# A change to a kernel

A Trainium2 kernel in raw Bass. Each change is traced through the code before it is run; then its result is given, and at the end why.

## The inputs

From the reference program:

~~~python
D_MODEL = 1024
BATCH = 1
SEQ = 256
DEPTH = 4
N_MIXERS = 3
HEAD_DIM = 64
PLE_DIM = 256
D_FF = 4 * D_MODEL
NORM_EPS = 1e-6
NEG_INF = -1e30
Q_BLOCK = 128
REL_BUCKETS = 32
REL_MAX_DIST = 128
REL_HEADS = D_MODEL // HEAD_DIM
DA_HEADS = D_MODEL // (2 * HEAD_DIM)
DA_IN = 3 * D_MODEL
NSA_HEADS = D_MODEL // HEAD_DIM
NSA_KV_GROUPS = 4
NSA_GROUP_SIZE = NSA_HEADS // NSA_KV_GROUPS
NSA_CMP_LEN = 32
NSA_CMP_STRIDE = 16
NSA_CMP_HIDDEN = 256
NSA_SEL_LEN = 64
NSA_TOP_N = 16
NSA_WINDOW = 512
NSA_Q_CHUNK = 64
NSA_FORCE_SCORE = 1e4
NSA_KV_DIM = NSA_KV_GROUPS * HEAD_DIM
NSA_IN = NSA_HEADS * HEAD_DIM + 6 * NSA_KV_DIM + 3 * NSA_HEADS
FOX_HEADS = D_MODEL // HEAD_DIM
FOX_IN = 3 * D_MODEL + FOX_HEADS
N_DA = (DEPTH + 2) // 3
N_NSA = (DEPTH + 1) // 3
N_FOX = DEPTH // 3
DEPTH_2 = 2
D_FF_2 = 2816
SSD_EXPAND = 2
SSD_D_INNER = SSD_EXPAND * D_MODEL
SSD_HEAD_DIM = 64
SSD_HEADS = SSD_D_INNER // SSD_HEAD_DIM
SSD_GROUPS = 4
SSD_HPG = SSD_HEADS // SSD_GROUPS
def setup_inputs(seed=0):
    out = dict(first_inputs(seed))
    for name, value in second_inputs(seed + 1).items():
        if name != "x":
            out[name + "_2"] = value
    return out
def setup_inputs(seed=0):
    import zlib
    import numpy as np
    out = dict(_drawn_inputs(seed))
    spreads = {}
    factors = {'da_subln': 2.905,
     'ln_ffn1_2': 8.0,
     'ln_mix_2': 7.162,
     'conv_b_2': 30.361,
     'd_skip_2': 28.112,
     'ssd_norm_2': 39.371,
     'q_lora_norm_2': 8.0,
     'kv_lora_norm_2': 8.0,
     'q_norm_2': 8.0,
     'k_norm_2': 8.0,
     'ln_ffn2_2': 8.0}
    for name, (base, spread) in spreads.items():
        noise = np.random.default_rng([zlib.crc32(name.encode()), seed]).standard_normal(out[name].shape)
        drawn = base * np.exp(spread * noise) if base else spread * noise
        out[name] = __import__('jax').numpy.asarray(drawn.astype(out[name].dtype))
    for name, factor in factors.items():
        out[name] = (out[name] * factor).astype(out[name].dtype)
    return out
~~~

## The kernel

This version passes the check below. Parts that the changes do not touch are left out, as marked.

~~~python
import math
from contextlib import ExitStack, contextmanager
import numpy as np
import concourse.bass as bass
from concourse import mybir
from concourse.alu_op_type import AluOpType as ALU
F32 = mybir.dt.float32
F32R = mybir.dt.float32r
I32 = mybir.dt.int32
ACT = mybir.ActivationFunctionType
AX = mybir.AxisListType
P = 128
D = 1024
S = 256
NT = S // P
# ... lines 16 to 19 left out
NS = 4
# ... lines 21 to 23 left out
NCMP = (S - 32) // 16 + 1
# ... lines 25 to 32 left out
        self.eng, self.n, self.per, self.i, self.last = eng, {}, {}, None, None
        self.m = 0
    def adds(self, s, k=1):
        self.n[s] = self.n.get(s, 0) + k
        self.last = s
        return k
    def skip(self, s, k=1):
        self.n[s] = self.n.get(s, 0) + k
    def sofar(self, s, back=0):
        v = self.n.get(s, 0) - back
        if self.i is not None and self.per.get(s, 0):
            return self.i * self.per[s] + v
        return v
    def next(self, s, k=1):
        self.skip(s, k)
        return self.sofar(s)
# ... lines 49 to 94 left out
    for half in range(2):
# ... lines 96 to 111 left out
def build(nc, d, out, stop=None):
    ctx = ExitStack()
    with ctx:
# ... lines 115 to 133 left out
        ps = ctx.enter_context(nc.psum_tensor("ps", [P, 8, 512], F32))
# ... lines 135 to 150 left out
        s_d = sem("s_d")
# ... lines 152 to 163 left out
        s_ol = sem("s_ol")
# ... lines 165 to 174 left out
        s_tp = sem("s_tp")
# ... lines 176 to 184 left out
        s_od = sem("s_od")
# ... lines 186 to 195 left out
        s_mix = sem("s_mix")
        s_mixp = sem("s_mixp")
        s_mixa = sem("s_mixa")
# ... lines 199 to 245 left out
        qk = view(ar, 0, [P, DC, 2, S])
        vv = view(ar, 4096, [P, NT, D])
        bias = view(ar, 6144, [P, H64, S])
# ... lines 249 to 251 left out
        orow = yT[:, :, :].rearrange("p c t -> p (c t)").rearrange("p (q n) -> p q n", q=NT)
# ... lines 253 to 262 left out
        bank = lambda b: ps[:, b, :].rearrange("p (g t) -> p g t", g=2)
# ... lines 264 to 278 left out
        def sp_cols(E, w, cols, kc):
            v, half = wv(raw, E.m % NS, cols, kc), kc // 2
            src = w.rearrange("(k p) n -> p k n", p=P)
            load(E, [(v[:, 0:half, :], src[:, 0:half, :]), (v[:, half:, :], src[:, half:, :])], cols * kc)
        def sp_wide(E, w, cols, kc=DC):
# ... lines 284 to 300 left out
        def sp_glu(E, w13, w2, between=None):
# ... lines 302 to 342 left out
        def pe_T(E, xa, xb, b0, s, cols=S, kc=DC, k0=0, first=True, final=True, width=S, between=None):
# ... lines 344 to 372 left out
        def pe_wide(E, b0, s, between=None):
# ... lines 374 to 388 left out
        def pe_pair(E, b0, s, after=None, xa=ah, xb=al, first=True, final=True, s2=None):
# ... lines 390 to 402 left out
        def pe_rows(E, xa, xb, out, s, cols=512, kcs=(4, 4)):
# ... lines 404 to 420 left out
        def pe_sums(E, pair, pairs, b, at=0):
# ... lines 422 to 455 left out
        def act_square(E, pair, src, s=s_sq):
            nc.scalar.activation(sq[:, 2 * pair:2 * pair + 2, :], src, ACT.Square).then_inc(s, E.adds(s))
        def act_std(E, nch, b):
            E.eng.wait_ge(s_ss, E.next(s_ss))
            nc.scalar.activation(std, ps[:, b, S:S + 2], ACT.Sqrt, scale=1.0 / (nch * P), bias=epsc).then_inc(s_std, E.adds(s_std))
        epsc = sm[:, 612:613]
# ... lines 462 to 466 left out
        def dve_rstd(E):
            E.eng.wait_ge(s_std, E.next(s_std))
            nc.vector.reciprocal(r2, std).then_inc(s_rt, E.adds(s_rt))
# ... lines 470 to 472 left out
        def act_normed(E, nch, b, oh, mid=0, hi=0):
# ... lines 474 to 476 left out
            for c in range(nch):
                E.eng.wait_ge(s_un, E.next(s_un))
                nc.scalar.activation(oh[:, c, :], tn[:, c, :], ACT.Copy).then_inc(s_oh, E.adds(s_oh))
            for _ in range(hi):
                act_hi(E)
        def dve_normed(E, src, gcol, nch, b, oh, ol, mid=0, lo=0):
# ... lines 483 to 486 left out
            def low(c):
                E.eng.wait_ge(s_oh, E.next(s_oh))
                nc.vector.tensor_tensor(ol[:, c, :], tn[:, c, :], oh[:, c, :].bitcast(F32), ALU.subtract).then_inc(s_ol, E.adds(s_ol))
# ... lines 490 to 497 left out
        def act_scaled(E, gcol, squares=True, his=(), chunks=range(DC), freed=False):
            for c in chunks:
# ... lines 500 to 507 left out
                else:
                    nc.scalar.activation(ah[:, c, :], xT[:, c, :], ACT.Copy, scale=gcol(c)).then_inc(s_oh, E.adds(s_oh))
# ... lines 510 to 519 left out
        def act_rows_post(E, gcol, squares, ahead):
# ... lines 521 to 525 left out
            def root(q):
                E.eng.wait_ge(s_yh, E.next(s_yh))
                nc.scalar.activation(std[:, q:q + 1], std[:, q:q + 1], ACT.Sqrt, scale=1.0 / D, bias=epsc).then_inc(s_yd, E.adds(s_yd))
            def scaled(q):
                E.eng.wait_ge(s_yk, E.next(s_yk))
                nc.scalar.activation(orow[:, q, 0:512], ps[:, 4 + 2 * q, :], ACT.Copy, scale=r2[:, q:q + 1]).then_inc(s_ywa, E.adds(s_ywa))
# ... lines 532 to 541 left out
        def dve_rows_post(E, post, gcol, ahead):
            for _ in range(ahead):
                dve_lo(E)
            for q in range(NT):
# ... lines 546 to 548 left out
                nc.vector.reciprocal(r2[:, q:q + 1], std[:, q:q + 1]).then_inc(s_yk, E.adds(s_yk))
                E.eng.wait_ge(s_yk, E.sofar(s_yk))
                nc.vector.tensor_scalar(orow[:, q, 512:D], ps[:, 5 + 2 * q, :], r2[:, q:q + 1], None, ALU.mult).then_inc(s_ywd, E.adds(s_ywd))
# ... lines 552 to 560 left out
        def pe_row_chunks(E, b):
            for c in (2 * b, 2 * b + 1):
                for q in range(NT):
                    o = ps[:, 6 + b % 2, (c % 2) * S + q * P:(c % 2) * S + (q + 1) * P]
                    last = nc.tensor.transpose(o, orow[:, q, c * P:(c + 1) * P], ident[:, :])
            last.then_inc(s_yt, E.adds(s_yt))
        def pe_held(n, b):
            for _ in range(n):
                nc.tensor.matmul(ps[:, b, 0:S], ah[:, 0, 0:P], ah[:, 0], start=True, stop=True)
        def pe_rows_turned(E, held=0):
            pe_held(held, 0)
            E.eng.wait_ge(s_ywa, E.next(s_ywa, 2))
            E.eng.wait_ge(s_ywd, E.next(s_ywd, 2))
            for b in range(2):
                pe_row_chunks(E, b)
# ... lines 576 to 586 stand in the diff
                            w = slice(512 * h, 512 * h + 512)
                            last = mm3(ps[:, 4 + 2 * q + h, :], ah[:, 2 * u + k, t], al[:, 2 * u + k, t], a[:, k, w], b[:, k, w],
                                       u == 0 and k == 0, u == 3 and k == 1)
# ... lines 590 to 595 stand in the diff
        def pe_down(E, u, n, s, after=None):
            E.eng.wait_ge(s_hl, E.next(s_hl))
            blk, a, b = pe_block(E, D, 2)
            for m in range(DC):
# ... lines 600 to 605 left out
                elif u == n - 1 and m % 2:
                    last.then_inc(s, E.adds(s))
                if u == n - 1 and after is not None:
# ... lines 609 to 715 left out
        def act_ple(E, gcol):
            act_hi(E)
            def gate(j):
                E.eng.wait_ge(s_mm, E.next(s_mm))
                nc.scalar.activation(sg[:, 2 * j:2 * j + 2, :], bank(4 + j), ACT.Tanh, scale=0.5).then_inc(s_sg, E.adds(s_sg))
# ... lines 721 to 780 left out
        def pe_glu(E, s_up, final=False):
# ... lines 782 to 823 left out
        def act_glu(E, final=False):
# ... lines 825 to 831 left out
            for u in range(N_GLU):
# ... lines 833 to 835 left out
                nc.scalar.activation(tg[:, u % 2], gr[:, u % 2], ACT.Tanh, scale=0.5).then_inc(s_hh, E.adds(s_hh))
# ... lines 837 to 844 left out
            for q in range(NT):
                E.eng.wait_ge(s_dn, E.next(s_dn))
                nc.scalar.activation(orow[:, q, 0:512], ps[:, 4 + 2 * q, :], ACT.Copy).then_inc(s_ywa, E.adds(s_ywa))
                E.skip(s_dn)
        def dve_rows(E):
            for q in range(NT):
                E.eng.wait_ge(s_dn, E.next(s_dn, 2))
                nc.vector.tensor_copy(orow[:, q, 512:D], ps[:, 5 + 2 * q, :]).then_inc(s_ywd, E.adds(s_ywd))
# ... lines 853 to 883 left out
        def dve_added(E, scale, gcol=None, los=(0, 0, 0, 1), s=s_x, ready=s_md, b0=4):
            for b in range(4):
                x = xT[:, 2 * b:2 * b + 2, :]
                E.eng.wait_ge(ready, E.next(ready))
                nc.vector.scalar_tensor_tensor(out=x, in0=bank(b0 + b), scalar=scale, in1=x, op0=ALU.mult, op1=ALU.add).then_inc(s, E.adds(s, 2))
# ... lines 889 to 896 left out
        v4 = vv.rearrange("p q (j n) -> p q j n", n=P)
# ... lines 898 to 904 left out
        def pe_attention(E, n, score, value, wide, last=None):
            scd, e, pc, od = (E.n.get(s, 0) for s in (s_scd, s_e, s_pc, s_od))
            def scores(j):
                if j >= 2:
                    E.eng.wait_ge(s_scd, scd + j - 1)
# ... lines 910 to 921 left out
            def values(j):
                E.eng.wait_ge(s_pc, pc + j + 1)
                if j >= 2:
                    E.eng.wait_ge(s_od, od + j - 1)
# ... lines 926 to 947 left out
        def pe_strip(E, kind, b, m, blk, s=s_mm):
# ... lines 949 to 958 left out
        def act_strip(E, kind, i, b, rooted="k"):
            if kind in rooted:
                E.skip(s_kd)
            else:
                E.eng.wait_ge(s_mm, E.next(s_mm))
                if kind == "v":
                    for q in range(NT):
                        last = nc.scalar.activation(vv[:, q, S * i:S * i + S], bank(b)[:, q, :], ACT.Copy, scale=r2[:, q:q + 1])
                    last.then_inc(s_ev, E.adds(s_ev))
                else:
                    nc.scalar.activation(qk[:, 2 * i:2 * i + 2, 0, :], bank(b), ACT.Copy).then_inc(s_ev, E.adds(s_ev))
            act_hi(E)
        stb = st[:, :].unsqueeze(1).to_broadcast([P, 2, S])
        def dve_strip(E, kind, i, b):
            E.eng.wait_ge(s_km, E.next(s_km))
            nc.vector.tensor_tensor(qk[:, 2 * i:2 * i + 2, "qk".index(kind), :], bank(b), stb, ALU.mult).then_inc(s_kd, E.adds(s_kd))
        def pe_scores(E, score, j, scd):
            if j >= 2:
                E.eng.wait_ge(s_scd, scd + j - 1)
            for c in range(2):
                for q, (a, b) in enumerate(COLS):
                    mm = score(j, c, slice(q * P, (q + 1) * P), slice(0, b - a), ps[:, 2 * (j % 2) + c, a:b])
            mm.then_inc(s_sc, E.adds(s_sc))
        def evictions(E, rooted):
            evicted, n = {}, {s_ev: E.n.get(s_ev, 0), s_kd: E.n.get(s_kd, 0)}
            for strip in FIRST + LATER:
                s = s_kd if strip[0] in rooted else s_ev
# ... lines 986 to 992 stand in the diff
                E.eng.wait_ge(s_e, e + j + 1)
# ... lines 994 to 997 left out
                        mm = nc.tensor.transpose(ps[:, 4 + c, t * P:(t + 1) * P], scb[:, j % 2, c, t * P:(t + 1) * P], ident[:, :])
# ... lines 999 to 1010 stand in the diff
                mm.then_inc(s_o, E.adds(s_o))
            def begun(s):
                E.eng.wait_ge(*evicted[order[order.index(s) - 1]])
# ... lines 1014 to 1016 left out
            def ended(s, blk):
                pe_strip(E, s[0], 7, 1, blk, s_km if s[0] in rooted else s_mm)
            for j in range(n):
                if j + 1 < n:
                    if j % 2:
                        E.eng.wait_ge(*evicted["q", (j + 1) // 2])
                        E.eng.wait_ge(*evicted["k", (j + 1) // 2])
                    pe_scores(E, score, j + 1, scd)
# ... lines 1025 to 1032 stand in the diff
                if len(AHEAD[j]) > 1:
                    blk = begun(AHEAD[j][1])
                    ended(AHEAD[j][1], blk)
            for s in (s_e, s_pc, s_od):
                E.skip(s, n)
# ... lines 1038 to 1044 stand in the diff
                    for q, (a, b) in enumerate(COLS):
                        x = scb[:, j % 2, c, a:b]
                        act = nc.scalar.activation(x, x, ACT.Exp, bias=nm[:, j % 2, c, q:q + 1], accum_out=sums[:, j % 4, c, q:q + 1])
                act.then_inc(s_e, E.adds(s_e))
            def probs(j):
                E.eng.wait_ge(s_pt, E.next(s_pt))
                nc.scalar.activation(ptb[j % 2][:, :, :], ps[:, 4:6, 0:384], ACT.Copy).then_inc(s_pc, E.adds(s_pc))
            def square(j):
                E.eng.wait_ge(s_od, E.next(s_od))
                if E.seen(s_hn, 1):
                    E.eng.wait_ge(s_hn, E.sofar(s_hn, 1))
                for q in range(NT):
                    act = nc.scalar.activation(osq[:, j % 2, q, :], o4[:, q, j, :], ACT.Square, accum_out=hs[:, 8 * q + j:8 * q + j + 1])
                act.then_inc(s_hn, E.adds(s_hn))
            exps(0)
# ... lines 1060 to 1067 stand in the diff
                else:
                    probs(j)
                if squares and j >= 2:
# ... lines 1071 to 1082 stand in the diff
                    E.eng.wait_ge(s_pt, pt + j - 1)
                for q, (a, b) in enumerate(COLS):
                    w = b - a
                    scale = 0.125 if kind == "fox" else r8[:, q:q + 1]
                    tab = bias[:, 2 * (j % 8):2 * (j % 8) + 2, S - w:] if table else mask[:, S - w:].unsqueeze(1).to_broadcast([P, 2, w])
                    op = nc.vector.scalar_tensor_tensor(out=scb[:, j % 2, :, a:b], in0=ps[:, 2 * (j % 2):2 * (j % 2) + 2, a:b], scalar=scale, in1=tab,
# ... lines 1089 to 1094 left out
            def out(j):
                r = rs[:, j % 2]
                E.eng.wait_ge(s_e, E.next(s_e))
                nc.vector.reciprocal(r, sums[:, j % 4]).then_inc(s_d, E.adds(s_d))
                E.eng.wait_ge(s_d, E.sofar(s_d))
                if kind == "da":
                    nc.vector.tensor_scalar(r[:, 1, :], r[:, 1, :], lamn[:, lamL[0]:lamL[0] + 1], None, ALU.mult).then_inc(s_d, E.adds(s_d))
                    E.eng.wait_ge(s_d, E.sofar(s_d))
                if kind == "nsa":
# ... lines 1104 to 1106 left out
                src = ps[:, ob(j), :].rearrange("p (c q n) -> p c q n", c=2, q=NT)[:, :, :, 0:wide]
                rb = r.unsqueeze(3).to_broadcast([P, 2, NT, wide])
                if wide == P:
                    dst = orow.rearrange("p q (j c n) -> p c q j n", c=2, n=P)[:, :, :, j % 4, :]
                else:
                    dst = orow.rearrange("p q (j c n) -> p c q j n", c=2, n=64)[:, :, :, j % 8, :]
                if kind == "da":
                    nc.vector.tensor_tensor(otmp[:, :, :, :], src, rb, ALU.mult).then_inc(s_d, E.adds(s_d))
                    E.eng.wait_ge(s_d, E.sofar(s_d))
                    nc.vector.tensor_tensor(o4[:, :, j, :], otmp[:, 0], otmp[:, 1], ALU.add).then_inc(s_od, E.adds(s_od))
                elif kind == "nsa":
                    t = otmp[:, :, :, 0:wide]
                    nc.vector.tensor_tensor(t, src, rb, ALU.mult).then_inc(s_d, E.adds(s_d))
                    E.eng.wait_ge(s_d, E.sofar(s_d))
                    nc.vector.tensor_tensor(dst, dst, t, ALU.add).then_inc(s_od, E.adds(s_od))
                else:
                    nc.vector.tensor_tensor(dst, src, rb, ALU.mult).then_inc(s_od, E.adds(s_od))
            scaled(0)
            if not strips:
                scaled(1)
            for j in range(n):
                if strips:
                    if kind == "fox":
# ... lines 1130 to 1134 left out
                elif j + 2 < n:
# ... lines 1136 to 1138 left out
                if strips:
                    for _ in AHEAD[j - 1] if j else FIRST[3:]:
                        dve_lo(E)
# ... lines 1142 to 1147 stand in the diff
            def score(j, c, qs, keys, o):
                lo = slice(64 * c, 64 * c + 64)
                if fox:
                    nc.tensor.matmul(o, fsel[lo, j, :], fcl[lo, keys], start=True, stop=False)
                return nc.tensor.matmul(o, qk[lo, j % 8, 0, qs], keys_of(j)[lo, keys], start=not fox, stop=True)
            return score
        def pe_turn_bank(E, b, src):
            for c in (2 * b, 2 * b + 1):
                for q in range(NT):
# ... lines 1157 to 1169 stand in the diff
                    E.eng.wait_ge(s_od, od + n - 4)
                    for b in range(2):
                        pe_turn_bank(E, b, orow)
                return last
            def late(E):
                E.eng.wait_ge(s_od, E.sofar(s_od))
# ... lines 1176 to 1192 stand in the diff
                    last = nc.vector.scalar_tensor_tensor(out=ol[:, c, :], in0=bank(b)[:, c % 2, :], scalar=sc, in1=oh[:, c, :].bitcast(F32),
                                                          op0=ALU.mult, op1=ALU.subtract)
                last.then_inc(s_ol, E.adds(s_ol, 2))
        xrow = orow
# ... lines 1197 to 1204 left out
        subl = view(sm, 124, [P, 2])
# ... lines 1206 to 1240 left out
        def pool_start(E):
            e = E.eng
            e.wait_ge(s_mixa, 1)
            e.dma_start(scratch, brow[0:H64, :]).then_inc(s_scr, 16)
            e.wait_ge(s_scr, 16)
            e.dma_start(bias[:, :, :], bass.AP(scratch.tensor, 0, [[1, P], [512, H64], [1, S]])).then_inc(s_rows, 16)
        def pe_flip(E, half):
            if half:
                E.eng.wait_ge(s_mixa, E.next(s_mixa))
# ... lines 1250 to 1252 left out
            for b in range(4):
                at = 8 * half + 2 * b
                nc.tensor.matmul(ps[:, 2 + b, :], flip[:, :], bias[:, at:at + 2, :].rearrange("p h k -> p (h k)"), start=True, stop=True).then_inc(s_tp, E.adds(s_tp))
        def act_flip(E, half):
# ... lines 1257 to 1260 left out
            last.then_inc(s_mixa, E.adds(s_mixa))
# ... lines 1262 to 1287 left out
        def act_start(E, gcol):
# ... lines 1289 to 1293 left out
            for c in range(DC):
                E.eng.wait_ge(s_x0, c // 2 + 1)
                nc.scalar.activation(ah[:, c, :], xT[:, c, :], ACT.Copy, scale=gcol(c)).then_inc(s_oh, E.adds(s_oh))
                if c == 3:
                    E.eng.wait_ge(s_tp, E.next(s_tp, 2))
                    nc.scalar.activation(brow[0:H64, :], ps[0:H64, 1, :], ACT.Copy).then_inc(s_mixa, E.adds(s_mixa))
# ... lines 1300 to 1305 left out
        def act_lam(E):
            E.eng.wait_ge(s_mix, E.next(s_mix))
            nc.scalar.activation(lsum[:, :, :], lsum[:, :, :], ACT.Exp).then_inc(s_mixa, E.adds(s_mixa))
# ... lines 1309 to 1321 left out
        def dve_lam(E):
# ... lines 1323 to 1326 left out
            nc.vector.tensor_reduce(lsum[:, :, :], lprod[:, :, :, :], AX.X, ALU.add).then_inc(s_mix, E.adds(s_mix))
        def dve_lam_end(E):
            E.eng.wait_ge(s_mixa, E.next(s_mixa, 2))
            for n, layer in enumerate(DA_L):
                nc.vector.tensor_scalar(lamn[:, n:n + 1], lsum[:, n, 1:2], lsum[:, n, 0:1], -LAM_INIT[layer], ALU.subtract, ALU.add).then_inc(s_d, E.adds(s_d))
                nc.vector.tensor_scalar(subl[:, n:n + 1], g2[:, n:n + 1], 1.0 - LAM_INIT[layer], None, ALU.mult).then_inc(s_d, E.adds(s_d))
        g1 = lambda layer, which: (lambda c: gT[:, (layer * 4 + which) * DC + c:(layer * 4 + which) * DC + c + 1])
        gg = lambda name, layer, n: (lambda c: g2[:, G2[name] + layer * n + c:G2[name] + layer * n + c + 1])
        def sp_qkv(E, w, between=None, narrow=None):
# ... lines 1336 to 1343 left out
        def pe_first(E, b, s=s_mm):
# ... lines 1345 to 1347 left out
        hs = view(sm, 128, [P, 16])
# ... lines 1349 to 1355 left out
        def pe_da(E, layer):
            evicted, scd = evictions(E, "k"), E.n.get(s_scd, 0)
            score = pe_scores_heads(lambda j: qk[:, j, 1, :])
            if layer == 0:
                pe_chunks(E, 0, s_mm)
                pe_T(E, ah, al, 1, s_km)
            else:
                pe_pair(E, 0, s_mm, s2=s_km)
            pe_value_strip(E, 6)
            E.eng.wait_ge(s_st, E.next(s_st))
            if layer == 0:
                pe_flip(E, 0)
                pe_first(E, 7)
                pe_flip(E, 1)
                E.eng.wait_ge(*evicted["q", 0])
                E.eng.wait_ge(*evicted["k", 0])
                pe_scores(E, score, 0, scd)
                E.eng.wait_ge(s_mixa, E.next(s_mixa))
            else:
                blk = pe_block(E, S, DC)
                pe_strip(E, "q", 7, 0, blk)
                E.eng.wait_ge(*evicted["q", 0])
                E.eng.wait_ge(*evicted["k", 0])
# ... lines 1379 to 1388 stand in the diff
            E.eng.wait_ge(s_rs, E.next(s_rs))
            act_strip(E, "v", 0, 6)
            if layer == 0:
                act_flip(E, 0)
# ... lines 1393 to 1409 stand in the diff
            sp_mlp(E, d["mlp_w1"][layer], d["mlp_w2"][layer])
            E.eng.wait_ge(s_x, 24 * layer + 8)
# ... lines 1412 to 1433 left out
        def pe_fox(E):
            evicted, scd = evictions(E, "qk"), E.n.get(s_scd, 0)
            score = pe_scores_heads(lambda j: qk[:, j, 1, :], True)
            pe_pair(E, 0, s_km)
            pe_added_sums(E, 3, 3)
            pe_narrow(E, 16, 8, ah, al, 2, s_km)
            pe_spread(E, 3, s_rs)
            pe_first(E, 6)
            E.eng.wait_ge(s_st, E.next(s_st))
            pe_first(E, 7, s_km)
            E.skip(s_mix)
            E.skip(s_mixa)
# ... lines 1446 to 1455 stand in the diff
            nc.scalar.activation(fn[0:H64, :], fn[0:H64, :], ACT.Exp).then_inc(s_a, E.adds(s_a))
            E.eng.wait_ge(E.last, E.sofar(E.last))
            nc.scalar.activation(fn[0:H64, :], fn[0:H64, :], ACT.Ln, bias=1.0).then_inc(s_mixa, E.adds(s_mixa))
        def act_fox(E):
            act_std(E, DC, 3)
            act_strip(E, "q", 0, 0, "qk")
            act_strip(E, "k", 0, 1, "qk")
            E.eng.wait_ge(s_rs, E.next(s_rs))
# ... lines 1464 to 1470 stand in the diff
            for at in (65, 97):
                E.eng.wait_ge(s_d, E.sofar(s_d))
# ... lines 1473 to 1488 left out
            nc.vector.scalar_tensor_tensor(out=fn[h, :], in0=fx[h, :], scalar=-1.0, in1=fx[h, :], op0=ALU.mult, op1=ALU.min).then_inc(s_mix, E.adds(s_mix))
            dve_lo(E)
            E.eng.wait_ge(s_mixa, E.next(s_mixa))
# ... lines 1492 to 1500 left out
            for at in (32, 96):
                last = nc.vector.tensor_tensor(fcl[at:at + H64, :], fc[h, :], fcl[h, :].bitcast(F32), ALU.subtract)
# ... lines 1503 to 1510 stand in the diff
        kk = [view(ar, 10240, [P, 4, 16, 16]), view(ar, 11264, [P, 4, 16, 16])]
# ... lines 1512 to 1538 left out
        def pe_nsa(E):
# ... lines 1540 to 1575 left out
            E.eng.wait_ge(s_mix, E.next(s_mix))
# ... lines 1577 to 1583 left out
            E.eng.wait_ge(s_mixa, E.next(s_mixa, 3))
# ... lines 1585 to 1594 left out
            for q in range(NT):
                if q:
                    E.eng.wait_ge(s_mix, E.next(s_mix))
                else:
                    if E.seen(s_mix):
                        E.eng.wait_ge(s_mix, E.sofar(s_mix))
# ... lines 1601 to 1603 left out
                E.eng.wait_ge(s_mixa, E.next(s_mixa))
# ... lines 1605 to 1609 left out
            early, late = pe_turn_half(16)
# ... lines 1611 to 1613 left out
        def act_nsa(E):
# ... lines 1615 to 1643 left out
            for v in range(2):
# ... lines 1645 to 1651 left out
                if v == 0:
                    E.eng.wait_ge(s_tp, E.next(s_tp))
                    nc.scalar.activation(gu, ps[:, 0:2, 0:P].rearrange("p v (m n) -> p v m n", m=2)[:, :, :, 0:60], ACT.Copy).then_inc(s_mixa, E.adds(s_mixa))
                    E.eng.wait_ge(s_mix, E.next(s_mix))
                    nc.scalar.activation(ge, gz, ACT.Exp, scale=-2.0 * math.sqrt(2.0 / math.pi)).then_inc(s_mixa, E.adds(s_mixa))
# ... lines 1657 to 1662 left out
            last.then_inc(s_mixa, E.adds(s_mixa))
            E.skip(s_mixp)
            E.eng.wait_ge(s_mix, E.next(s_mix))
            nc.scalar.activation(pc[:, :, 0:NCMP], pc[:, :, 0:NCMP], ACT.Exp).then_inc(s_mixa, E.adds(s_mixa))
# ... lines 1667 to 1676 left out
            for q in range(NT):
                E.eng.wait_ge(s_mixp, E.next(s_mixp))
                nc.scalar.activation(pcT[:, :, :], ps[:, 5, :].rearrange("p (g n) -> p g n", g=4), ACT.Copy).then_inc(s_mixa, E.adds(s_mixa))
# ... lines 1680 to 1686 left out
        def dve_nsa(E):
# ... lines 1688 to 1698 left out
            nc.vector.reciprocal(gates[:, :, :], gates[:, :, :]).then_inc(s_d, E.adds(s_d))
# ... lines 1700 to 1712 left out
            E.eng.wait_ge(s_mixa, E.next(s_mixa))
# ... lines 1714 to 1719 left out
            nc.vector.tensor_tensor(gz, gz, gu, ALU.mult).then_inc(s_mix, E.adds(s_mix))
            E.eng.wait_ge(s_mixa, E.next(s_mixa))
            nc.vector.tensor_scalar(ge, ge, 1.0, None, ALU.add).then_inc(s_d, E.adds(s_d))
            E.eng.wait_ge(E.last, E.sofar(E.last))
            nc.vector.reciprocal(ge, ge).then_inc(s_d, E.adds(s_d))
            E.eng.wait_ge(E.last, E.sofar(E.last))
            nc.vector.tensor_tensor(ge, ge, gu, ALU.mult).then_inc(s_mix, E.adds(s_mix))
# ... lines 1727 to 1733 left out
            E.eng.wait_ge(s_mixa, E.next(s_mixa))
            E.eng.wait_ge(s_mixp, E.next(s_mixp))
            p15 = pc[:, :, 0:NCMP]
            for c in range(2):
                for q in range(NT):
                    half = pc.rearrange("p (q a c) n -> p q a c n", q=NT, c=2)[:, q, :, c, 0:NCMP]
# ... lines 1740 to 1745 left out
            nc.vector.tensor_tensor(p15, p15, cmx[:, :].unsqueeze(2).to_broadcast([P, 32, NCMP]), ALU.subtract).then_inc(s_mix, E.adds(s_mix))
            E.eng.wait_ge(s_mixa, E.next(s_mixa))
            nc.vector.tensor_reduce(csm[:, :], p15, AX.X, ALU.add).then_inc(s_d, E.adds(s_d))
            E.eng.wait_ge(E.last, E.sofar(E.last))
            nc.vector.reciprocal(csm[:, :], csm[:, :]).then_inc(s_d, E.adds(s_d))
# ... lines 1751 to 1758 left out
            nc.vector.tensor_tensor(p15, p15, csm[:, :].unsqueeze(2).to_broadcast([P, 32, NCMP]), ALU.mult).then_inc(s_mix, E.adds(s_mix))
            dve_lo(E)
            dve_lo(E)
            for q in range(NT):
# ... lines 1763 to 1765 left out
                nc.vector.tensor_copy(orow[:, q, :].rearrange("p (b n) -> p b n", b=2), ps[:, 6:8, :]).then_inc(s_mix, E.adds(s_mix))
# ... lines 1767 to 1880 left out
        def pe_ssd(E, layer):
# ... lines 1882 to 1885 left out
            def x_rows(s):
                E.eng.wait_ge(s_mix, E.next(s_mix))
# ... lines 1888 to 1914 left out
            def exponents(g, q):
                half = slice(64 * (g // 2), 64 * (g // 2) + 64)
# ... lines 1917 to 2028 left out
        def act_ssd(E, layer):
            four, eight, dt = 4 * layer, 8 * layer, 9 * layer
            E.eng.wait_ge(s_tp, E.next(s_tp))
            nc.scalar.activation(cw[:, :], ps[:, 6, 0:120], ACT.Copy, scale=0.5).then_inc(s_mixa, E.adds(s_mixa))
            E.eng.wait_ge(s_mixa, E.sofar(s_mixa))
# ... lines 2034 to 2040 left out
            for i in range(13):
# ... lines 2042 to 2050 left out
                if i == 1:
                    E.eng.wait_ge(s_mm, E.next(s_mm))
                    nc.scalar.activation(alog[0:32, :], alog[0:32, :], ACT.Exp)
                    nc.scalar.activation(dx[0:32, :], ps[0:32, 7, 0:S], ACT.Identity, bias=dtb[0:32, :]).then_inc(s_dt, 1)
# ... lines 2055 to 2058 left out
                if i == 2:
# ... lines 2060 to 2062 left out
                    nc.scalar.activation(dn[0:32, :], dn[0:32, :], ACT.Ln, bias=1.0).then_inc(s_dt, 1)
# ... lines 2064 to 2088 left out
            def gate_z(q):
                E.eng.wait_ge(s_mm, E.next(s_mm))
                nc.scalar.activation(zt[:, q, :], ps[:, q, :], ACT.Tanh, scale=0.5).then_inc(s_zt, 1)
# ... lines 2092 to 2150 left out
        def dve_latent(E, src, gcol, r, nch, at, oh, ol):
            def low(c):
                E.eng.wait_ge(s_oh, E.next(s_oh))
                nc.vector.tensor_tensor(ol[:, c, :], tn[:, at + c, :], oh[:, c, :].bitcast(F32), ALU.subtract).then_inc(s_ol, E.adds(s_ol))
# ... lines 2155 to 2160 left out
        def dve_ssd(E, layer):
# ... lines 2162 to 2168 left out
            E.eng.wait_ge(s_mixa, E.next(s_mixa))
            for i in range(13):
# ... lines 2171 to 2189 left out
                if i >= 1:
# ... lines 2191 to 2194 left out
                    if j < 8:
                        last.then_inc(s_mix, E.adds(s_mix))
# ... lines 2197 to 2285 left out
            nc.vector.reciprocal(nrm[:, :], nrm[:, :]).then_inc(s_rt, E.adds(s_rt))
# ... lines 2287 to 2321 left out
        def pe_mla(E, layer):
# ... lines 2323 to 2382 left out
            scd, e, pc, od, sg = (E.n.get(s, 0) for s in (s_scd, s_e, s_pc, s_od, s_sg))
            def scores(j):
                if j >= 2:
                    E.eng.wait_ge(s_scd, scd + j - 1)
# ... lines 2387 to 2396 left out
            def values(j):
                E.eng.wait_ge(s_pc, pc + j + 1)
                if j:
                    E.eng.wait_ge(s_od, od + j)
# ... lines 2401 to 2428 left out
            E.eng.wait_ge(s_od, od + 3)
# ... lines 2430 to 2433 left out
            E.eng.wait_ge(s_od, E.sofar(s_od))
# ... lines 2435 to 2443 left out
        def act_mla(E, layer, gcol):
# ... lines 2445 to 2458 left out
            nc.scalar.activation(kn[:, :, :], kn[:, :, :], ACT.Sqrt, scale=1.0 / 192, bias=epsc).then_inc(s_kc, 1)
            for b in range(4):
# ... lines 2461 to 2463 left out
                nc.scalar.activation(ge1[:, b % 2], bank(b), ACT.Tanh, scale=0.5).then_inc(s_sg, E.adds(s_sg))
# ... lines 2465 to 2468 left out
            for b in range(4):
                E.eng.wait_ge(s_tp, E.next(s_tp))
                nc.scalar.activation(qkn[:, 2 * b:2 * b + 2, 1, :], bank(4 + b), ACT.Copy, scale=gqk).then_inc(s_ev, E.adds(s_ev))
# ... lines 2472 to 2486 left out
            nc.scalar.activation(rq[:, :], rq[:, :], ACT.Sqrt, bias=e192).then_inc(s_qc, 1)
            def gate(b):
                E.eng.wait_ge(s_mm, E.next(s_mm))
                nc.scalar.activation(ge2[b][:, :, :], bank(7), ACT.Tanh, scale=0.5).then_inc(s_sg, E.adds(s_sg))
# ... lines 2491 to 2501 left out
            def turned(b):
                E.eng.wait_ge(s_tp, E.next(s_tp))
                for c in (2 * b, 2 * b + 1):
                    last = nc.scalar.activation(ah[:, c, :], bank(b)[:, c % 2, :], ACT.Copy)
                last.then_inc(s_uh, E.adds(s_uh))
# ... lines 2507 to 2593 left out
        def dve_mla(E, layer, gcol):
# ... lines 2595 to 2605 left out
            nc.vector.reciprocal(kn[:, :, :], kn[:, :, :]).then_inc(s_d, E.adds(s_d))
# ... lines 2607 to 2622 left out
            nc.vector.reciprocal(rq[:, :], rq[:, :]).then_inc(s_d, E.adds(s_d))
# ... lines 2624 to 2636 left out
            def out(j):
                r = rs[:, j % 2]
                E.eng.wait_ge(s_e, E.next(s_e))
                nc.vector.reciprocal(r, sums[:, j % 3]).then_inc(s_d, E.adds(s_d))
# ... lines 2641 to 2644 left out
                nc.vector.tensor_tensor(dst, src, r.unsqueeze(3).to_broadcast([P, 2, NT, P]), ALU.mult).then_inc(s_od, E.adds(s_od))
            def turned(b):
                E.eng.wait_ge(s_uh, E.next(s_uh))
                for c in (2 * b, 2 * b + 1):
                    last = nc.vector.tensor_tensor(al[:, c, :], bank(b)[:, c % 2, :], ah[:, c, :].bitcast(F32), ALU.subtract)
                last.then_inc(s_ol, E.adds(s_ol, 2))
# ... lines 2651 to 2724 left out
        def _(eng):
            E = Track(eng)
            sp_first(E)
            for layer in range(DEPTH):
# ... lines 2729 to 2731 left out
                elif layer == 1:
# ... lines 2733 to 2749 left out
        def _(eng):
            E = Track(eng)
# ... lines 2752 to 2763 stand in the diff
                pe_second(E, layer)
            if E.m != len(sizes):
                raise ValueError(f"{E.m} blocks used, {len(sizes)} loaded")
        @block.scalar
        def _(eng):
            E = Track(eng)
            act_first(E)
            act_start(E, g1(0, 0))
            act_lam(E)
# ... lines 2773 to 2780 stand in the diff
                    act_fox(E)
                act_rows_post(E, g1(layer, 2), True, 3)
# ... lines 2783 to 2790 left out
        def _(eng):
# ... lines 2792 to 2794 left out
            for layer in range(DEPTH):
                if layer % 3 == 0:
# ... lines 2797 to 2803 left out
                        dve_lo(E)
                    if layer == 0:
# ... lines 2806 to 2814 stand in the diff
                    dve_fox(E)
                dve_rows_post(E, g1(layer, 1), g1(layer, 2), 3)
# ... lines 2817 to 2829 left out
def kernel(**inputs):
# ... lines 2831 to 2835 left out
    for name, a in {**given, **shape_constants()}.items():
        arrays[f"in_{name}"] = a
        d[name] = nc.dram_tensor(f"in_{name}", a.shape, mybir.dt.from_np(a.dtype), kind="ExternalInput").ap()
    out = nc.dram_tensor("out_0", (1, S, D), F32, kind="ExternalOutput").ap()
# ... lines 2840 to 2842 left out
~~~

## The check

Each version is built for the chip and then run in the instruction-level simulator with its race detector on. The run must end, and the outputs must be finite and agree with the reference within bounds. A version can fail by a data race, a semaphore race, a deadlock, NaN or inf, wrong values, a read of memory that it has not written, or a refusal by the build. The simulator fills memory that was never written with NaN and refuses most reads of bytes that still belong to an earlier tile.

## Change 1, to the kernel above

~~~diff
--- before.py
+++ after.py
@@ -576,11 +576,13 @@
         def pe_rows_later(E, k):
             if k in (1, 3):
                 pe_row_chunks(E, 2 + k // 2)
-        def pe_outs(E):
+        def pe_outs(E, late):
             for u in range(4):
                 E.eng.wait_ge(s_ol, E.next(s_ol, 2))
                 blk, a, b = pe_block(E, D, 2)
                 for q in range(NT):
+                    if u == 0 and q == 1:
+                        E.eng.wait_ge(s_od, E.sofar(s_od))
                     t = slice(q * P, (q + 1) * P)
                     for h in range(2):
                         for k in range(2):
@@ -590,6 +592,8 @@
                         if u == 3 and (q, h) != (1, 1):
                             last.then_inc(s_mm, E.adds(s_mm))
                 ends(E, blk, last, s_mm if u == 3 else s_wd)
+                if u == 0 and late is not None:
+                    late()
         yps = ps[:, 4:8, :].rearrange("p b (g t) -> p (b g) t", g=2)
         N_MLP = F_MLP // S
         N_GLU = F_GLU // S
@@ -986,7 +990,7 @@
                 n[s] += 1
                 evicted[strip] = s, n[s]
             return evicted
-        def pe_attention_strips(E, score, value, wide, evicted, scd, rooted="k", last=None):
+        def pe_attention_strips(E, score, value, wide, evicted, scd, rooted="k", tail=None):
             n, e, pc, od = 8, *(E.n.get(s, 0) for s in (s_e, s_pc, s_od))
             order = FIRST + LATER
             def turn(j):
@@ -999,12 +1003,14 @@
                 mm.then_inc(s_pt, E.adds(s_pt))
             def values(j):
                 E.eng.wait_ge(s_pc, pc + j + 1)
-                if j:
+                if j == n - 1:
+                    E.eng.wait_ge(s_od, od + j - 1)
+                elif j and j < n - 2:
                     E.eng.wait_ge(s_od, od + j)
                 if j % 2 == 0:
                     E.eng.wait_ge(*evicted["v", j // 2])
                 for c in range(2):
-                    o = ps[:, 6, c * S:(c + 1) * S]
+                    o = ps[:, 7 if j == n - 2 else 6, c * S:(c + 1) * S]
                     nc.tensor.matmul(o[:, 0:wide], ptb[j % 2][:, c, 0:P], value(j, c, 0), start=True, stop=True)
                     nc.tensor.matmul(o[:, P:P + wide], ptb[j % 2][:, c, P:2 * P], value(j, c, 0), start=True, stop=False)
                     mm = nc.tensor.matmul(o[:, P:P + wide], ptb[j % 2][:, c, 2 * P:], value(j, c, 1), start=False, stop=True)
@@ -1025,8 +1031,8 @@
                 if AHEAD[j]:
                     blk = begun(AHEAD[j][0])
                 turn(j)
-                if j + 1 == n and last is not None:
-                    last(od)
+                if j + 2 >= n and tail is not None:
+                    tail(j + 2 - n, od)
                 if AHEAD[j]:
                     ended(AHEAD[j][0], blk)
                 values(j)
@@ -1038,7 +1044,7 @@
             E.skip(s_scd, n)
             for strip in order:
                 E.skip(evicted[strip][0])
-        def act_attention(E, n, squares=False, strips=False, rooted="k"):
+        def act_attention(E, n, squares=False, strips=False, rooted="k", tail=None, finish=None):
             def exps(j):
                 E.eng.wait_ge(s_mx, E.next(s_mx))
                 for c in range(2):
@@ -1060,8 +1066,12 @@
             for j in range(n):
                 if strips:
                     probs(j)
+                if j + 2 == n and tail is not None:
+                    tail(0)
                 if j + 1 < n:
                     exps(j + 1)
+                if j + 2 == n and tail is not None:
+                    tail(1)
                 if strips:
                     for kind, i in AHEAD[j]:
                         act_strip(E, kind, i, 7, rooted)
@@ -1071,12 +1081,13 @@
                     square(j - 2)
             if squares:
                 square(n - 2)
+                finish()
                 square(n - 1)
             else:
                 E.skip(s_od, n)
-        def dve_attention(E, n, kind, table, wide=64, strips=False):
+        def dve_attention(E, n, kind, table, wide=64, strips=False, tail=None):
             pt = E.n.get(s_pt, 0)
-            ob = lambda j: 6 if strips else 6 + j % 2
+            ob = lambda j: (7 if j == n - 2 else 6) if strips else 6 + j % 2
             def scaled(j):
                 E.eng.wait_ge(s_sc, E.next(s_sc))
                 if j >= 2:
@@ -1142,6 +1153,8 @@
                     for of, i in AHEAD[j]:
                         if of == "k":
                             dve_strip(E, of, i, 7)
+            if tail is not None:
+                tail()
             out(n - 1)
             E.skip(s_pt, n)
         def pe_scores_heads(keys_of, fox=False):
@@ -1157,13 +1170,6 @@
                     o = ps[:, b, (c % 2) * S + q * P:(c % 2) * S + (q + 1) * P]
                     last = nc.tensor.transpose(o, src[:, q, c * P:(c + 1) * P], ident[:, :])
             last.then_inc(s_tp, E.adds(s_tp))
-        def pe_turn(E, src, ready, step=0):
-            for b in range(4):
-                if step:
-                    E.eng.wait_ge(ready, E.next(ready, step))
-                elif b == 0:
-                    E.eng.wait_ge(ready, E.sofar(ready))
-                pe_turn_bank(E, b, src)
         def pe_turn_half(n):
             def early(E):
                 def last(od):
@@ -1176,17 +1182,25 @@
                 for b in range(2, 4):
                     pe_turn_bank(E, b, orow)
             return early, late
-        def act_turn(E, scale=1.0, oh=None):
+        def pe_turn_tail(E):
+            def tail(i, od):
+                E.eng.wait_ge(s_od, od + 4 + 2 * i)
+                for b in ((0, 1), (2,))[i]:
+                    pe_turn_bank(E, b, orow)
+            def late():
+                pe_turn_bank(E, 3, orow)
+            return tail, late
+        def act_turn(E, scale=1.0, oh=None, banks=range(4)):
             oh = ah if oh is None else oh
-            for b in range(4):
+            for b in banks:
                 E.eng.wait_ge(s_tp, E.next(s_tp))
                 for c in (2 * b, 2 * b + 1):
                     sc = scale(c) if callable(scale) else scale
                     last = nc.scalar.activation(oh[:, c, :], bank(b)[:, c % 2, :], ACT.Copy, scale=sc)
                 last.then_inc(s_uh, E.adds(s_uh))
-        def dve_turn(E, scale=1.0, oh=None, ol=None):
+        def dve_turn(E, scale=1.0, oh=None, ol=None, banks=range(4)):
             oh, ol = (ah, al) if oh is None else (oh, ol)
-            for b in range(4):
+            for b in banks:
                 E.eng.wait_ge(s_uh, E.next(s_uh))
                 for c in (2 * b, 2 * b + 1):
                     sc = scale(c) if callable(scale) else scale
@@ -1379,10 +1393,18 @@
                 pe_scores(E, score, 0, scd)
                 pe_strip(E, "q", 7, 1, blk)
             pe_attention_strips(E, score, lambda j, c, t: v4[:, t, j, :], P, evicted, scd)
-            E.skip(s_mixa)
-            pe_held(32, 7)
-            pe_turn(E, orow, s_mix, 1)
+            E.skip(s_mixa, 2)
+            def turned(banks):
+                for b in banks:
+                    E.eng.wait_ge(s_mix, E.next(s_mix))
+                    pe_turn_bank(E, b, orow)
+            turned((0, 1))
+            return lambda: turned((2, 3))
         def act_da(E, layer):
+            gain = lambda c: subl[:, layer // 3:layer // 3 + 1]
+            def root(i):
+                if i:
+                    act_subln(E, 0)
             act_std(E, DC, 3)
             act_strip(E, "q", 0, 0)
             act_strip(E, "k", 0, 1)
@@ -1393,17 +1415,20 @@
             act_strip(E, "q", 1, 7)
             if layer == 0:
                 act_flip(E, 1)
-            act_attention(E, 8, True, True)
-        def act_subln(E):
+            act_attention(E, 8, True, True, tail=root, finish=lambda: act_turn(E, gain, banks=(0, 1)))
+        h3 = hs.rearrange("p (q j) -> p q j", q=NT)
+        def act_subln(E, half):
             E.eng.wait_ge(s_hn, E.sofar(s_hn))
-            nc.scalar.activation(hs[:, :], hs[:, :], ACT.Sqrt, scale=1.0 / P, bias=epsc).then_inc(s_mixa, E.adds(s_mixa))
-            E.skip(s_mix, 4)
-        def dve_subln(E):
+            h = h3[:, :, 4 * half:4 * half + 4]
+            nc.scalar.activation(h, h, ACT.Sqrt, scale=1.0 / P, bias=epsc).then_inc(s_mixa, E.adds(s_mixa))
+            E.skip(s_mix, 2)
+        def dve_subln(E, half):
             E.eng.wait_ge(s_mixa, E.next(s_mixa))
-            nc.vector.reciprocal(hs[:, :], hs[:, :]).then_inc(s_d, E.adds(s_d))
+            h = h3[:, :, 4 * half:4 * half + 4]
+            nc.vector.reciprocal(h, h).then_inc(s_d, E.adds(s_d))
             E.eng.wait_ge(s_d, E.sofar(s_d))
-            h3 = hs.rearrange("p (q j) -> p q j", q=NT)
-            for b in range(4):
+            E.eng.wait_ge(s_od, E.sofar(s_od))
+            for b in (2 * half, 2 * half + 1):
                 o, r = o4[:, :, 2 * b:2 * b + 2, :], h3[:, :, 2 * b:2 * b + 2]
                 nc.vector.tensor_tensor(o, o, r.unsqueeze(3).to_broadcast([P, NT, 2, P]), ALU.mult).then_inc(s_mix, E.adds(s_mix))
         def sp_rest(E, layer):
@@ -1446,10 +1471,10 @@
             E.eng.wait_ge(*evicted["q", 0])
             E.eng.wait_ge(*evicted["k", 0])
             E.eng.wait_ge(s_go, E.next(s_go))
-            early, late = pe_turn_half(8)
+            tail, late = pe_turn_tail(E)
             pe_scores(E, score, 0, scd)
-            pe_attention_strips(E, score, lambda j, c, t: v4[:, t, j, 64 * c:64 * c + 64], 64, evicted, scd, "qk", early(E))
-            late(E)
+            pe_attention_strips(E, score, lambda j, c, t: v4[:, t, j, 64 * c:64 * c + 64], 64, evicted, scd, "qk", tail)
+            return late
         def act_forget(E):
             act_hi(E)
             E.eng.wait_ge(s_mix, E.next(s_mix))
@@ -1464,7 +1489,7 @@
             act_forget(E)
             act_strip(E, "v", 0, 6, "qk")
             act_strip(E, "q", 1, 7, "qk")
-            act_attention(E, 8, False, True, "qk")
+            act_attention(E, 8, False, True, "qk", tail=lambda i: act_turn(E, banks=(i,)))
             act_turn(E)
         def dve_fox(E):
             nc.vector.tensor_tensor(fpk, ident[:, 0:16:2], ident[:, 32:48:2], ALU.add).then_inc(s_d, E.adds(s_d))
@@ -1503,8 +1528,8 @@
             last.then_inc(s_go, E.adds(s_go))
             for _ in range(2):
                 dve_lo(E)
-            dve_attention(E, 8, "fox", False, 64, True)
-            dve_turn(E)
+            dve_attention(E, 8, "fox", False, 64, True, tail=lambda: dve_turn(E, banks=(0, 1)))
+            dve_turn(E, banks=(2, 3))
         qn = lambda c: qk[:, c, 0, :]
         vsel = view(ar, 4096, [P, NT, DC, 64])
         vwin = view(ar, 5120, [P, NT, DC, 64])
@@ -2752,12 +2777,12 @@
             pe_start(E)
             for layer in range(DEPTH):
                 if layer % 3 == 0:
-                    pe_da(E, layer)
+                    late = pe_da(E, layer)
                 elif layer == 1:
-                    pe_nsa(E)
+                    late = pe_nsa(E)
                 else:
-                    pe_fox(E)
-                pe_outs(E)
+                    late = pe_fox(E)
+                pe_outs(E, late)
                 pe_mlp(E)
                 pe_ple(E)
             for layer in range(DEPTH2):
@@ -2773,8 +2798,8 @@
             for layer in range(DEPTH):
                 if layer % 3 == 0:
                     act_da(E, layer)
-                    act_subln(E)
-                    act_turn(E, lambda c: subl[:, layer // 3:layer // 3 + 1])
+                    act_subln(E, 1)
+                    act_turn(E, lambda c: subl[:, layer // 3:layer // 3 + 1], banks=(2, 3))
                 elif layer == 1:
                     act_nsa(E)
                 else:
@@ -2806,9 +2831,11 @@
                         dve_lam_end(E)
                         E.skip(s_rows, 16)
                         E.eng.wait_ge(s_mixa, E.next(s_mixa, 2))
-                    dve_attention(E, 8, "da", True, P, True)
-                    dve_subln(E)
-                    dve_turn(E, lambda c: subl[:, layer // 3:layer // 3 + 1])
+                    dve_attention(E, 8, "da", True, P, True, tail=lambda: dve_subln(E, 0))
+                    gain = lambda c: subl[:, layer // 3:layer // 3 + 1]
+                    dve_turn(E, gain, banks=(0, 1))
+                    dve_subln(E, 1)
+                    dve_turn(E, gain, banks=(2, 3))
                 elif layer == 1:
                     dve_nsa(E)
                 else:
~~~

### Trace

**Step 1. The hunks.**
- `pe_outs(E, late)`: a wait on `s_od` before q=1 of u=0 (banks 6, 7), and `late()` after u=0.
- `pe_attention_strips`: `values(6)` moves to bank 7; the `s_od` waits change; `last` becomes `tail(i, od)` at j=6 and j=7.
- `act_attention`: `tail(0)` and `tail(1)` around `exps(7)`; `finish()` between `square(6)` and `square(7)`.
- `dve_attention`: `ob` gives bank 7 for j=6; `tail()` before `out(7)`.
- `pe_turn` is removed. `pe_turn_tail` is added (banks 0, 1; then 2; then 3, on `s_tp`). `act_turn` and `dve_turn` take `banks=range(4)`.
- `pe_da`: turns 0, 1 and returns a closure for 2, 3; `pe_held` goes.
- `act_da`, `act_subln`, `dve_subln`: halves of `hs`, on `s_mixa` and `s_mix`.
- `pe_fox`, `act_fox`, `dve_fox`: the tails.
- The PE, ACT and DVE drivers pass `late`, `banks` and `tail`.

**Step 2. Attention banks.** Does `values(6)` overwrite something live in bank 7? Earlier users are the strips there. The PE waits for `evicted["v", 3]` at j=6, and DVE reads the same bank through `7 if j == n - 2 else 6`. The contents of `AHEAD` are left out, so whether a strip follows v3 cannot be told. `values(7)` reuses bank 6 after `s_od >= od + 6`, which is `out(5)`, the last reader of bank 6. That agrees with the new `ob`.

**Step 3. DA counts.** At j=6, `square` has been issued for j=0..3, since `square(j - 2)` comes after the tail. `act_subln(E, 0)` waits for those four `s_hn` and takes columns 0..3 of each q. It increments `s_mixa` once per half, two in all; the PE skips 2. DVE takes one per half. DVE increments `s_mix` twice per half, and the PE consumes two in `turned((0, 1))` and two in the returned closure. ACT skips 2 per half. All totals match.

**Step 4. DA progress.** Could ACT's `finish` block `square(7)` for ever? `finish` waits for `s_tp` from `turned((0, 1))`, which needs `s_mix` from `dve_subln(E, 0)`. That stands before `out(7)` on DVE and needs only `s_mixa` from j=6. The PE reaches `turned` after `values(7)`, which needs `out(5)`. `out(7)` needs only `values(7)` and `exps(7)`. No cycle. Afterwards `act_turn(..., banks=(2, 3))` takes the other two `s_tp`, so 4 are produced and 4 are waited for.

**Step 5. DA memory.** `turned` writes banks 0 and 1, last used by scores j=6. `scaled(6)` precedes `exps(6)`, which `turn(6)` waited for through `s_e`. Banks 2 and 3 belong to j=7, and `turn(7)` likewise waited for `e + 8`. In `pe_outs`, banks 4 and 5 were read by `probs(7)`, which `values(7)` waited for through `s_pc`. Banks 6 and 7 are guarded by the new `E.sofar(s_od)`. `dve_subln` overwrites the first four heads after their squares, through `s_hn` and `s_mixa`.

**Step 6. NSA.** `pe_nsa` ends in left-out lines. If nothing is returned, `late is not None` skips the call. The printed lines show no contradiction.

**Step 7. Fox, PE side.** Let the count of `s_tp` on entry to the turns be T. `tail(0)` at j=6 turns banks 0 and 1: T+1, T+2. `tail(1)` at j=7 turns bank 2: T+3. `late()`, after u=0 of `pe_outs`, turns bank 3: T+4. The PE produces four increments.

**Step 8. Fox, ACT side.** `tail=lambda i: act_turn(E, banks=(i,))` is called with 0 and with 1 at j=6, consuming T+1 and T+2 and giving `s_uh` U+1, U+2. The next line is the unchanged `act_turn(E)`. Its default is `banks=range(4)`, not the remaining two. Does anything skip the first pair? No: each trip runs `E.eng.wait_ge(s_tp, E.next(s_tp))`. So ACT waits for T+3 and handles bank 0 again, T+4 and bank 1 again, then T+5 and T+6 for banks 2 and 3. In DA the matching call has `banks=(2, 3)`.

**Step 9. What the second bank 0 pass touches.** It reads PSUM bank 0 and writes `ah[:, 0, :]` and `ah[:, 1, :]`. Its gate T+3 comes from the PE's `tail(1)`, which is before `pe_outs` and itself knows only `s_od >= od + 6`. DVE meanwhile runs `dve_turn(E, banks=(0, 1))` after `out(6)`: it waits for U+1, reads bank 0 and `oh[:, 0, :]`, and writes `al`. Then PE u=0 waits for `s_ol` and reads `ah[:, 0, t]` and `ah[:, 1, t]`. Does anything make ACT wait for these readers? Neither `s_ol` nor a PE mark after u=0 stands in `act_turn` before this bank 0 pass. In the other direction, u=0 waits on `s_ol` for DVE's bank 0 work, which needs U+1 from the first pass and not U+3 from the second; its wait for `out(7)` before q=1 needs no U+3 either. Write and reads are therefore unordered. Identical values do not remove the conflict.

The PSUM page of the Trainium skill also counts ScalarE and VectorE reads of one bank × quadrant as a collision, and both engines read bank 0 here.

**Step 10. The second bank 1 pass.** ACT waits for T+4, from `late()`. The PE goes straight on to u=1, which reads `ah[:, 2, t]` and `ah[:, 3, t]` once `s_ol` from DVE's bank 1 work is there. ACT rewrites those chunks at the same time. A second unordered pair.

**Step 11. After that.** U+3 and U+4 come from the repeated banks, so DVE's banks 2 and 3 use `ah` chunks 4..7 from before the turn: stale data, passed on to u=2 and u=3. ACT then stands at T+5. The PE's next step printed, `pe_rows_turned`, waits for `s_ywa`, which ACT produces in `act_rows_post`, behind the stuck wait. If no other `s_tp` increment comes first in left-out lines, the run hangs here.

**Step 12. Weighing.** Layers 0 and 1 show no fault in the printed lines. In layer 2 the full `act_turn(E)` rewrites `ah` chunks 0..3 without order against DVE and PE reads; that comes earlier than the missing T+5. The hang follows and is a serious rival, but the race is present on every schedule and is met first. The forecast is a data race on `ah` (with bank 0), with a hang behind it.

Verdict before the run: it fails with a data race (chance of passing: 3 in 100).

### Result

The version failed with a data race.

~~~text
PsumBankConflict: PSUM bank conflict (core 0): Activation READ(ps) and the earlier DVE READ(ps) both use PSUM bank 0, partitions 0-31, and nothing orders them: the earlier instruction is DVE instruction #790 and engine Activation is only synchronized with DVE instructions through #785.
Prior Instruction I-26191 : DVE TensorScalarPtr out=[dt.float32r@ahl_set+768:[[4096, 128], [1, 256]]] in=[dt.float32@ps_set+256:[[4096, 128], [1, 256]], 1, dt.float32@ahl_set+512:[[4096, 128], [1, 256]]] op0=AluOpType.mult reverse0=False op1=AluOpType.subtract reverse1=False apply_transpose=False is_tensor_scalar_addr=False is_scalar_tensor_tensor=True is_tensor_tensor_scan=False negate_second_output=False  update:S[s_ol]+=2
Current Instruction I-22205 : ACT Activation wait:S[s_tp]>=27 out=[dt.float32r@ahl_set:[[4096, 128], [1, 256]]] in=[dt.float32@ps_set:[[4096, 128], [1, 256]], 0, 1, 0] func=ActivationFunctionType.Copy 
~~~

## Trying a fix

Steps 8 and 9 found this. ACT's `s_tp>=27` is T+3, opening the repeated bank 0 pass; DVE #790 is `dve_turn`'s bank 0 read with `s_ol` += 2, and ACT knows DVE only through #785. Fox's bare `act_turn(E)` must cover only banks 2 and 3.

~~~diff
--- before.py
+++ after.py
@@ -1491,5 +1491,5 @@
             act_strip(E, "q", 1, 7, "qk")
             act_attention(E, 8, False, True, "qk", tail=lambda i: act_turn(E, banks=(i,)))
-            act_turn(E)
+            act_turn(E, banks=(2, 3))
         def dve_fox(E):
             nc.vector.tensor_tensor(fpk, ident[:, 0:16:2], ident[:, 32:48:2], ALU.add).then_inc(s_d, E.adds(s_d))
~~~

ACT now takes T+1 and T+2 in the tails, then T+3 for bank 2 and T+4 for bank 3, matching the PE's four increments. The repeated bank 0 and 1 passes disappear, and U+3 and U+4 again mean `ah` chunks 4 to 7, so the hang goes too. Bank 3's turn follows the `s_od` wait in `pe_outs`. The remaining risk is a hidden fault later in layer 2 or in layer 3. Chance of passing: 88 in 100.

The patched version passed the check.

The pass confirms that, with banks 2 and 3 named, ACT's waits on `s_tp` and DVE's on `s_uh` fit their producers through layer 3 and the later layers; the patched version was not run on a chip. The patch cures the fault at its source, adds no wait, and keeps both tails and the late bank 3 turn. No other printed `act_turn` call repeats a bank that a tail took.

## Why change 1 failed

The deciding rule is on the PSUM page of the Trainium skill: two engines on one bank and quadrant must be ordered, reads against reads included. On a chip, two reads that collide in time can return wrong data.

In the original kernel the same `act_turn(E)` was the only conversion of each bank, and DVE read a bank only after it, through `s_uh`.

The trace in hindsight. Step 8 decided it, by running `act_turn(E)` from bank 0 a second time. Step 9 named the reported pair in its last paragraph, with the PSUM rule; step 12 put `ah` first and the bank in brackets, while the run stopped at the bank.

Step 4 is false in "needs only `s_mixa` from j=6": `dve_subln` also waits on `s_d` and on `E.eng.wait_ge(s_od, E.sofar(s_od))`. Both are DVE's own increments, so no cycle follows. Its account of what `out(7)` needs rests partly on left-out lines, as do step 6 and, for `AHEAD`, step 2.

Step 12 is too broad in "without order against DVE and PE reads" where it covers chunks 2 and 3. Their repeat waits for T+4 from `late()`, which follows the wait of u=0 for `out(7)`, and DVE issues `out(7)` after `dve_turn(E, banks=(0, 1))`. For those chunks only the PE's reads are unordered, as step 10 has it.

The races on `ah` in steps 9 and 10, and the stale chunks and missing T+5 of step 11, were not shown by the failing run. The hang also rested on left-out lines. The patched version leaves no room for any of them, since ACT takes exactly T+1 to T+4.

To carry over. When part of a loop over PSUM banks is moved earlier into a callback, check that the call left behind covers only the remaining banks. Count its waits against the producer's increments, and check which reader of a repeated bank each wait really orders.
